# A change to a kernel

A Trainium2 kernel in Tile. Each change is traced through the code before it is run; then its result is given, and at the end why.

## The inputs

From the reference program:

~~~python
D_MODEL = 2048
BATCH = 1
SEQ = 512
DEPTH = 1
CHUNK = 64
EPS = 1e-6
MIN_FORGET = 1e-30
A_VAL = 128
A_KEY = 128
A_VW = D_MODEL // 2
A_HEADS = A_VW // A_VAL
A_KW = A_HEADS * A_KEY
B_WIDTH = D_MODEL // 2
B_WINDOWS = (2, 4, 8, 16)
B_GROUPS = len(B_WINDOWS)
B_GW = B_WIDTH // B_GROUPS
IN_SIZES = (A_KW, A_KW, A_VW, A_VW, B_WIDTH, B_WIDTH, D_MODEL, D_MODEL)
IN_COLS = sum(IN_SIZES)
IN_SPLITS = [int(v) for v in np.cumsum(IN_SIZES)[:-1]]
kernel_name = "hybrid_hgrn2_pool_gated_trunk"
_drawn_inputs = setup_inputs
def setup_inputs(seed: int = 0) -> dict:
    key = jax.random.key(seed)
    ks = jax.random.split(key, 16)
    nrm = jax.random.normal
    f32 = jnp.float32
    return {
        "x": nrm(ks[0], (BATCH, SEQ, D_MODEL), f32),
        "c": nrm(ks[1], (BATCH, D_MODEL), f32),
        "w_ada": nrm(ks[2], (DEPTH, D_MODEL, 3 * D_MODEL), f32) * (0.5 * D_MODEL ** -0.5),
        "b_ada": nrm(ks[3], (DEPTH, 3 * D_MODEL), f32) * 0.02,
        "norm_pre": 1.0 + 0.1 * nrm(ks[4], (DEPTH, D_MODEL), f32),
        "norm_post": 1.0 + 0.1 * nrm(ks[5], (DEPTH, D_MODEL), f32),
        "w_in": nrm(ks[6], (DEPTH, D_MODEL, IN_COLS), f32) * D_MODEL ** -0.5,
        "lower_bounds": nrm(ks[7], (DEPTH, A_KW), f32),
        "hgrn_norm": 1.0 + 0.1 * nrm(ks[8], (DEPTH, A_VW), f32),
        "pool_w": nrm(ks[9], (DEPTH, B_GROUPS, B_GW, B_GW), f32) * B_GW ** -0.5,
        "pool_scale": 1.0 + 0.1 * nrm(ks[10], (DEPTH, B_WIDTH), f32),
        "w_proj_a": nrm(ks[11], (DEPTH, A_VW, D_MODEL), f32) * A_VW ** -0.5,
        "w_proj_b": nrm(ks[12], (DEPTH, B_WIDTH, D_MODEL), f32) * B_WIDTH ** -0.5,
        "w_out": nrm(ks[13], (DEPTH, D_MODEL, D_MODEL), f32) * D_MODEL ** -0.5,
    }
def setup_inputs(seed=0):
    import zlib
    import numpy as np
    out = dict(_drawn_inputs(seed))
    spreads = {}
    factors = {}
    for name, (base, spread) in spreads.items():
        noise = np.random.default_rng([zlib.crc32(name.encode()), seed]).standard_normal(out[name].shape)
        drawn = base * np.exp(spread * noise) if base else spread * noise
        out[name] = __import__('jax').numpy.asarray(drawn.astype(out[name].dtype))
    for name, factor in factors.items():
        out[name] = (out[name] * factor).astype(out[name].dtype)
    return out
~~~

## The kernel

This version passes the check below. Parts that the changes do not touch are left out, as marked.

~~~python
from contextlib import ExitStack, nullcontext
from itertools import cycle
import concourse.bass as bass
import concourse.tile as tile
from concourse import mybir
from concourse.masks import make_identity
from concourse._compat import with_exitstack
F32 = mybir.dt.float32
F32R = mybir.dt.float32r
I32 = mybir.dt.int32
AF = mybir.ActivationFunctionType
ALU = mybir.AluOpType
P = 128
D = 2048
S = 512
KT = D // P
TT = S // P
NH = 8
EPS = 1e-6
MIN_FORGET = 1e-30
CH = 64
LN_SPLIT = 2.0**50
ZA_AT = 2
GATE_PER = 6
D0, D1, D2, D3, D4, D5, D6 = 21, 11, 13, 10, 6, 5, 6
WINDOWS = (2, 4, 8, 16)
OFF_Q, OFF_F, OFF_V, OFF_ZA = 0, 1024, 2048, 3072
OFF_VB, OFF_ZB, OFF_GA, OFF_GB = 4096, 5120, 6144, 8192
@with_exitstack
def trunk(ctx, tc, x, c, w_ada, b_ada, norm_pre, norm_post, w_in, lower_bounds, hgrn_norm,
          pool_w, pool_scale, w_proj_a, w_proj_b, w_out, out):
    nc = tc.nc
    x, w_ada, w_in, out = x[0], w_ada[0], w_in[0], out[0]
    pool_w, w_proj_a, w_proj_b, w_out = pool_w[0], w_proj_a[0], w_proj_b[0], w_out[0]
    const = ctx.enter_context(tc.tile_pool(name="const", bufs=1))
    act = ctx.enter_context(tc.tile_pool(name="act", bufs=1))
    ring = ctx.enter_context(tc.tile_pool(name="ring", bufs=1))
    small = ctx.enter_context(tc.tile_pool(name="small", bufs=2))
    dram = ctx.enter_context(tc.tile_pool(name="dram", bufs=1, space=bass.MemoryType.DRAM))
    ps = ctx.enter_context(tc.tile_pool(name="ps", bufs=4, space=bass.MemoryType.PSUM))
    stage1 = ctx.enter_context(ExitStack())
    p1 = stage1.enter_context(tc.tile_pool(name="p1", bufs=1, space=bass.MemoryType.PSUM))
    def t_h(name, dt=F32R):
        return act.tile([P, S], dt, tag="h", bufs=32, name=name)
    def t_s(name, dt=F32):
        return act.tile([P, S], dt, tag="s", bufs=32, name=name)
    def t_w(name, n=S, dt=F32):
        return act.tile([P, 544], dt, tag="w", bufs=10, name=name)[:, :n]
    def t_ps(name):
        return ps.tile([P, S], F32, tag="ps", name=name)
    def t_p1(tag, name, bufs=1):
        return p1.tile([P, S], F32, tag=tag, bufs=bufs, name=name)
    def t_pg(name):
        return pg.tile([P, S], F32, tag="pg", name=name)
    last_load = [None]
    def load(dst, src):
        if last_load[0] is None:
            d = nc.sync.dma_start(dst, src)
        else:
            with tc.issue_after(last_load[0]):
                d = nc.sync.dma_start(dst, src)
        last_load[0] = ins_of(d)
    last_hi, last_w = [None], [None]
    turn = cycle((0, 1))
    def ins_of(d):
        return getattr(d, "ins", d)
    in_order, last_mm = [False], [None]
    def matmul(o, lhsT, rhs, start, stop):
        if in_order[0] and last_mm[0] is not None:
            with tc.issue_after(last_mm[0]):
                d = nc.tensor.matmul(o, lhsT, rhs, start=start, stop=stop)
        else:
            d = nc.tensor.matmul(o, lhsT, rhs, start=start, stop=stop)
        last_mm[0] = ins_of(d)
    def transpose(o, src):
        with tc.issue_after(last_mm[0]):
            last_mm[0] = ins_of(nc.tensor.transpose(o, src, ident))
    steps, wait, heads_done, late = [], [0], [], []
    def tick(n=1):
        wait[0] -= n
        while steps and wait[0] <= 0:
            try:
                wait[0] += next(steps[0])
            except StopIteration:
                steps.pop(0)
        if not steps:
            wait[0] = 0
    def finish_heads(n):
        while steps and len(heads_done) < n:
            tick(1)
    ident = const.tile([P, P], F32, name="ident")
    make_identity(nc, ident)
    ones_f = t_w("ones_f", P)
    nc.vector.memset(ones_f, 1.0)
    ones = const.tile([P, 1], F32, name="ones")
    nc.vector.memset(ones, 1.0)
    ones_v = const.tile([P, P], F32R, name="ones_v")
    nc.vector.tensor_scalar(ones_v, ones_f, 1.0 / P, None, op0=ALU.mult)
    eps_t = const.tile([P, 1], F32, name="eps_t")
    nc.vector.memset(eps_t, EPS)
    scan_mask = const.tile([P, S], F32, name="scan_mask")
    nc.vector.memset(scan_mask, 1.0)
    nc.vector.memset(scan_mask.rearrange("p (c t) -> p c t", t=CH)[:, :, 0:1], 0.0)
    inv_pos = const.tile([P, 16], F32, name="inv_pos")
    for i in range(16):
        nc.gpsimd.memset(inv_pos[:, i:i + 1], 1.0 / (i + 1))
    def band_mask(name, step, lo, hi, m, nb, alloc=lambda name, n: const.tile([P, n], F32, name=name)):
        t = alloc(name, nb * m)
        nc.gpsimd.memset(t, 1.0)
        v = t.rearrange("p (b r) -> p b r", r=m)
        nc.gpsimd.affine_select(out=v, in_=v, compare_op=ALU.is_ge, fill=0.0, base=-lo,
                                pattern=[[-step, nb], [0, m]], channel_multiplier=1)
        nc.gpsimd.affine_select(out=v, in_=v, compare_op=ALU.is_ge, fill=0.0, base=hi,
                                pattern=[[step, nb], [0, m]], channel_multiplier=-1)
        return t
    masks = {m: [band_mask(f"mask_{m}_{i}", 4 * m, i * m, i * m + m - 1, (3 - i) * m, P // (4 * m)) for i in range(3)]
             for m in (2, 8)}
    mask_pair = const.tile([P, P], F32, name="mask_pair")
    for i in range(2):
        nc.gpsimd.tensor_copy(mask_pair.rearrange("p (b two) -> p b two", two=2)[:, :, i], band_mask(f"mask_pair_{i}", 2, 0, i, 1, CH, t_w))
    vec_in = const.tile([96, P], F32, name="vec_in")
    R_C, R_NP, R_SH, R_SC, R_LB, R_HN, R_PS, NR = 0, 16, 32, 48, 64, 72, 80, 88
    for r0, r1, src in (
        (R_C, R_NP, c), (R_NP, R_SH, norm_pre), (R_SH, R_LB, b_ada[:, 0:2 * D]),
        (R_LB, R_HN, lower_bounds), (R_HN, R_PS, hgrn_norm), (R_PS, NR, pool_scale),
    ):
        nc.scalar.dma_start(vec_in[r0:r1, :], src.rearrange("o (r p) -> (o r) p", p=P))
    def w_piece(name, src, k0, nk, c0, n, eng=None):
        raw = ring.tile([P, nk, n], F32, tag="raw", bufs=4, name=f"{name}_raw")
        load(raw, src[k0 * P:(k0 + nk) * P, c0:c0 + n].rearrange("(k p) n -> p k n", p=P))
        hi = ring.tile([P, nk, n], F32R, tag="whi", bufs=4, name=f"{name}_hi")
        lo = ring.tile([P, nk, n], F32R, tag="wlo", bufs=4, name=f"{name}_lo")
        last_w[0] = ins_of(nc.scalar.copy(hi, raw))
        (eng or (nc.gpsimd if steps and next(turn) else nc.vector)).tensor_sub(lo, raw, hi.bitcast(F32))
        return hi, lo
    def split(name, src, alloc, eng=None):
        hi, lo = alloc(f"{name}_hi", F32R), alloc(f"{name}_lo", F32R)
        last_hi[0] = ins_of(nc.scalar.copy(hi, src))
        (eng or nc.vector).tensor_sub(lo, src, hi.bitcast(F32))
        return hi, lo
    def mm3(o, wh, wl, xh, xl, first, last):
        matmul(o, wh, xh, first, False)
        matmul(o, wh, xl, False, False)
        matmul(o, wl, xh, False, last)
        if in_order[0]:
            tick()
    vp = t_p1("mod", "vec_ps")
    nc.tensor.transpose(vp[:, :NR], vec_in[:NR, :], ident[:NR, :NR])
    vec = const.tile([P, NR], F32, name="vec")
    nc.vector.tensor_copy(vec, vp[:, :NR])
    c_act = const.tile([P, KT], F32, name="c_act")
    c_done = nc.scalar.activation(c_act, vec[:, R_C:R_NP], AF.Silu)
    ada_acc, last_row = {}, [None]
    def ada(k0, rows):
        for k in rows:
            a = (t_h if k0 < 8 else t_s)(f"ada_{k0}_{k}", F32)
            load(a.rearrange("p (s n) -> p s n", s=2),
                 w_ada[k * P:(k + 1) * P, 0:2 * D].rearrange("p (s n) -> p s n", s=2)[:, :, k0 * P:(k0 + 2) * P])
            if k < 2:
                ada_acc[k0, k] = t_p1("acc", f"ada_acc_{k0}_{k}", 2)
            acc = ada_acc[k0, k % 2]
            if k0 == 0 and k % 2 == 0 and k < 13:
                matmul(spin, ident, a, True, True)
            if k < 2:
                last_row[0] = ins_of(nc.vector.tensor_scalar(acc, a, c_act[:, k:k + 1], None, op0=ALU.mult))
            else:
                o = ada_acc[k0] = t_w(f"ada_sum_{k0}") if k == KT - 1 else acc
                last_row[0] = ins_of(nc.vector.scalar_tensor_tensor(o, a, c_act[:, k:k + 1], acc, op0=ALU.mult, op1=ALU.add))
            if k == KT - 1:
                nc.vector.tensor_add(o, o, ada_acc[k0, 0])
    xq = [[t_s(f"x_{t}_{j}") for j in range(4)] for t in range(TT)]
    for t in range(TT):
        for j in range(4):
            load(xq[t][j], x[t * P:(t + 1) * P, j * S:(j + 1) * S])
    spin = t_p1("mod", "spin")
    in_order[0] = True
    ada(0, range(0, 3))
    def rsqrt_of(v, tag, r):
        r0 = small.tile([P, 1], F32, tag=f"{tag}_r", name=f"{tag}_r")
        y = small.tile([P, 1], F32, tag=f"{tag}_y", name=f"{tag}_y")
        nc.scalar.activation(r0, v, AF.Sqrt)
        nc.vector.reciprocal(r0, r0)
        nc.vector.scalar_tensor_tensor(y, r0, r0, v, op0=ALU.mult, op1=ALU.mult)
        nc.vector.tensor_scalar(y, y, -0.5, 1.5, op0=ALU.mult, op1=ALU.add)
        nc.vector.tensor_mul(r, r0, y)
    g_base = const.tile([P, KT], F32, name="g_base")
    nc.vector.scalar_tensor_tensor(g_base, vec[:, R_SC:R_LB], 1.0, vec[:, R_NP:R_SH], op0=ALU.add, op1=ALU.mult)
    warm = small.tile([P, 1], F32, tag="warm", name="warm")
    with tc.issue_after(ins_of(c_done)):
        sqrt_ready = nc.scalar.activation(warm, ones, AF.Sqrt)
    ssx = const.tile([P, TT, 4], F32, name="ssx")
    rx, rx_v, rx_y = (const.tile([P, TT], F32, name=f"rx{n}") for n in ("", "_v", "_y"))
    diag = [const.tile([P, P], F32, name=f"diag_{t}") for t in range(TT)]
    with tc.high_priority():
        for t in range(TT):
            for j in range(4):
                junk = t_w(f"junk_{t}_{j}")
                with tc.issue_after(ins_of(sqrt_ready)):
                    nc.scalar.activation(junk, xq[t][j], AF.Square, accum_out=ssx[:, t, j:j + 1])
        with tc.issue_after(last_row[0]):
            nc.vector.reduce_sum(rx_v, ssx, axis=mybir.AxisListType.X)
            rx_var = nc.vector.tensor_scalar(rx_v, rx_v, 1.0 / D, EPS, op0=ALU.mult, op1=ALU.add)
        nc.scalar.activation(rx, rx_v, AF.Sqrt)
        with tc.issue_after(ins_of(rx_var)):
            ada(0, range(3, 5))
        with tc.issue_after(last_row[0]):
            nc.vector.reciprocal(rx, rx)
            nc.vector.tensor_mul(rx_y, rx, rx)
            nc.vector.tensor_mul(rx_y, rx_y, rx_v)
            nc.vector.tensor_scalar(rx_y, rx_y, -0.5, 1.5, op0=ALU.mult, op1=ALU.add)
            rx_done = nc.vector.tensor_mul(rx, rx, rx_y)
        for t in range(TT):
            nc.scalar.activation(diag[t], ident, AF.Copy, scale=rx[:, t:t + 1])
        with tc.issue_after(ins_of(rx_done)):
            ada(0, range(5, KT))
    hh, hl = [None] * KT, [None] * KT
    def make_h(k0):
        acc = ada_acc[k0]
        mp = t_p1("mod", f"mod_ps_{k0}")
        sh = const.tile([P, 2], F32, name=f"sh_{k0}")
        g = const.tile([P, 2], F32, name=f"g_{k0}")
        for r in range(2):
            for i in (2 + r, r):
                matmul(mp[:, i:i + 1], acc[:, i * P:(i + 1) * P], ones, True, True)
        with tc.high_priority():
            for r in range(2):
                k = k0 + r
                nc.scalar.activation(g[:, r:r + 1], mp[:, 2 + r:3 + r], AF.Identity,
                                     scale=vec[:, R_NP + k:R_NP + k + 1], bias=g_base[:, k:k + 1])
                nc.scalar.activation(sh[:, r:r + 1], mp[:, r:r + 1], AF.Identity, bias=vec[:, R_SH + k:R_SH + k + 1])
        for r in range(2):
            yield
            k = k0 + r
            tp = t_p1("xT", f"xT_{k}")
            for t in range(TT):
                o, xs = tp[:, t * P:(t + 1) * P], xq[t][k // 4][:, (k % 4) * P:(k % 4 + 1) * P]
                if k < 4:
                    matmul(o, xs, diag[t], True, True)
                else:
                    transpose(o, xs)
            with tc.high_priority():
                hh[k], hl[k], hf = t_h(f"h_{k}_hi"), t_h(f"h_{k}_lo"), t_w(f"hf_{k}")
                nc.scalar.activation(hh[k], tp, AF.Identity, scale=g[:, r:r + 1], bias=sh[:, r:r + 1])
                last_hi[0] = ins_of(nc.scalar.activation(hf, tp, AF.Identity, scale=g[:, r:r + 1], bias=sh[:, r:r + 1]))
                nc.gpsimd.tensor_sub(hl[k], hf, hh[k].bitcast(F32))
    def cols(name, src, k0, nk, c0, xh, xl, outs, k_first, k_last, eng=None):
        cols_mm(w_piece(name, src, k0, nk, c0, P * len(outs), eng), k0, nk, xh, xl, outs, k_first, k_last)
    def cols_mm(w, k0, nk, xh, xl, outs, k_first, k_last):
        wh, wl = w
        for m, o in enumerate(outs):
            for r in range(nk):
                k = k0 + r
                mm3(o, wh[:, r, m * P:(m + 1) * P], wl[:, r, m * P:(m + 1) * P],
                    xh[k], xl[k], k == k_first, k == k_last)
    def proj2(name, src, nk, c0, xh, xl, outs):
        for k0 in range(0, nk, 4):
            cols(f"{name}_{k0}", src, k0, 4, c0, xh, xl, outs, 0, nk - 1)
    def in2(name, c0):
        outs = [t_ps(f"{name}_ps0"), t_ps(f"{name}_ps1")]
        proj2(name, w_in, KT, c0, hh, hl, outs)
        return outs
    a_raw, q_t, v_t = [None] * NH, [None] * NH, [[None] * TT for _ in range(2)]
    def evac_f(h, p):
        a_raw[h] = t_s(f"a_{h}")
        nc.scalar.copy(a_raw[h], p)
    def evac_q(h, p):
        q_t[h] = t_s(f"q_{h}")
        nc.scalar.activation(q_t[h], p, AF.Silu)
    def v_half(i):
        outs = [t_ps(f"v_{i}_ps{t}") for t in range(TT)]
        for k0 in range(0, KT, 2):
            wh, wl = w_piece(f"v_{i}_{k0}", w_in, k0, 2, OFF_V + i * S, S)
            for r in range(2):
                k = k0 + r
                for t in range(TT):
                    sl = slice(t * P, (t + 1) * P)
                    matmul(outs[t], hh[k][:, sl], wh[:, r], k == 0, False)
                    matmul(outs[t], hh[k][:, sl], wl[:, r], False, False)
                    matmul(outs[t], hl[k][:, sl], wh[:, r], False, k == KT - 1)
                    tick()
        for t in range(TT):
            v_t[i][t] = t_s(f"v_{i}_{t}")
            if t % 2:
                nc.scalar.copy(v_t[i][t], outs[t])
            else:
                nc.vector.tensor_copy(v_t[i][t], outs[t])
    y_dram = [dram.tile([NH, P, S], F32, name="ya_dram"), dram.tile([NH, P, S], F32, name="yb_dram")]
    sz_a = [None] * NH
    o_sb = [None] * NH
    def hgrn(h):
# ... lines 291 to 293 left out
        kk = t_w(f"k_{h}")
        nc.scalar.activation(kk, a_raw[h], AF.Sigmoid, scale=-1.0)
        nc.vector.tensor_scalar(kk, kk, oml_h, None, op0=ALU.mult)
        nc.vector.tensor_scalar(sg, sg, oml_h, lb_h, op0=ALU.mult, op1=ALU.add)
        nc.vector.tensor_scalar(sg, sg, MIN_FORGET, None, op0=ALU.max)
        l1 = t_w(f"l1_{h}")
        nc.vector.tensor_scalar(l1, sg, 1.0 / LN_SPLIT, None, op0=ALU.min)
        nc.vector.tensor_scalar(sg, sg, 1.0 / LN_SPLIT, None, op0=ALU.max)
        nc.scalar.activation(l1, l1, AF.Ln, scale=LN_SPLIT)
        nc.scalar.activation(sg, sg, AF.Ln)
        nc.vector.tensor_add(l1, l1, sg)
        v2 = lambda t: t.rearrange("p (b two) -> p b two", two=2)
        kp, qp = t_w(f"kp_{h}"), t_w(f"qp_{h}")
        nc.scalar.activation(v2(kp)[:, :, 0], v2(l1)[:, :, 1], AF.Exp, scale=0.5)
# ... lines 308 to 312 left out
        L = sg
# ... lines 314 to 317 left out
        def quarter_operands(m):
            nb = P // (4 * m)
            E = t_w(f"E_{h}_{m}")
# ... lines 321 to 368 left out
        E = t_w(f"E_{h}_{m}")
# ... lines 370 to 376 left out
        T = Lc[:, :, CH - 1]
        R = t_w(f"R_{h}")
        nc.vector.tensor_sub(R.rearrange("p (c t) -> p c t", t=CH), Lc[:, :, CH - 1:CH].to_broadcast([P, 8, CH]), Lc)
        nc.scalar.activation(R, R, AF.Exp)
        G = small.tile([P, 2, 8], F32, tag="G", name=f"G_{h}")
# ... lines 382 to 393 left out
        A = t_w(f"A_{h}")
# ... lines 395 to 399 left out
        def scaled(dst, src, c0, g):
            nc.vector.tensor_mul(dst.rearrange("p (c t) -> p c t", t=CH),
                                 src[:, c0 * CH:c0 * CH + dst.shape[1]].rearrange("p (c t) -> p c t", t=CH),
                                 G[:, g, c0:c0 + dst.shape[1] // CH].unsqueeze(2).to_broadcast([P, dst.shape[1] // CH, CH]))
        X, Y = t_w(f"X_{h}"), t_w(f"Y_{h}")
# ... lines 405 to 428 left out
        V = [v_t[h // 4][t][:, (h % 4) * P:(h % 4 + 1) * P] for t in range(TT)]
# ... lines 430 to 432 left out
        st = t_w(f"state_{h}_sb", P)
# ... lines 434 to 452 left out
        nc.scalar.activation(sq, ms, AF.Sqrt, bias=eps_t)
        def scale():
            nc.vector.reciprocal(sq, sq)
            nc.vector.tensor_mul(o, o, sq)
            o_sb[h] = o
            heads_done.append(h)
# ... lines 459 to 461 left out
    def gate_a(h, p):
        sz = t_w(f"sza_{h}")
        nc.scalar.activation(sz, p, AF.Silu)
        sz_a[h] = sz
    def finish_a(h):
        y = o_sb[h]
        nc.vector.scalar_tensor_tensor(y, y, vec[:, R_HN + h:R_HN + h + 1], sz_a[h], op0=ALU.mult, op1=ALU.mult)
        nc.gpsimd.dma_start(y_dram[0][h], y)
    pooled = [None] * NH
    def pool_tile(i, p):
        w = WINDOWS[i // 2]
        v = t_w(f"vb_{i}", 528)
        nc.vector.memset(v[:, 0:16], 0.0)
        nc.scalar.copy(v[:, 16:528], p)
        cur, n, lo = v, 1, 0
        while n < w:
            nxt = t_w(f"vb_{i}_{n}", 528)
            lo += n
            nc.vector.tensor_add(nxt[:, lo:528], cur[:, lo:528], cur[:, lo - n:528 - n])
            cur, n = nxt, 2 * n
        if w > 1:
            nc.vector.scalar_tensor_tensor(cur[:, 16:16 + w - 1], cur[:, 16:16 + w - 1], float(w),
                                           inv_pos[:, 0:w - 1], op0=ALU.mult, op1=ALU.mult)
        pl = t_w(f"pl_{i}")
        nc.vector.scalar_tensor_tensor(pl, cur[:, 16:528], 1.0 / w, v[:, 16:528], op0=ALU.mult, op1=ALU.subtract)
        pooled[i] = split(f"pl_{i}", pl, t_s)
    def pool_group(gi, zp):
        hi, lo = w_piece(f"pw_{gi}", pool_w[gi], 0, 2, 0, 256)
        for m in range(2):
            i = 2 * gi + m
# ... lines 492 to 494 left out
            for k in range(2):
                ph, pl = pooled[2 * gi + k]
                mm3(mx, hi[:, k, m * P:(m + 1) * P], lo[:, k, m * P:(m + 1) * P], ph, pl, k == 0, k == 1)
            y = t_w(f"yb_{i}")
            nc.vector.scalar_tensor_tensor(y, mx, vec[:, R_PS + i:R_PS + i + 1], sz, op0=ALU.mult, op1=ALU.mult)
            nc.gpsimd.dma_start(y_dram[1][i], y)
    gate = [None] * 4
    def gate_rows(j, k):
        if k == 0:
            gate[j] = t_w(f"gate_{j}")
        t = t_w(f"gw_{j}_{k}")
        load(t, w_ada[k * P:(k + 1) * P, 2 * D + j * S:2 * D + (j + 1) * S])
        if k == 0:
            nc.vector.tensor_scalar(gate[j], t, c_act[:, 0:1], None, op0=ALU.mult)
        else:
            nc.vector.scalar_tensor_tensor(gate[j], t, c_act[:, k:k + 1], gate[j], op0=ALU.mult, op1=ALU.add)
    def gate_finish(j):
        acc = gate[j]
        br = t_w(f"bg_{j}")
        load(br[0:1, :], b_ada[:, 2 * D + j * S:2 * D + (j + 1) * S])
        nc.vector.tensor_add(acc[0:1, :], acc[0:1, :], br[0:1, :])
        np_b = t_w(f"npost_{j}")
        load(np_b, norm_post[:, j * S:(j + 1) * S].to_broadcast([P, S]))
        gp = t_pg(f"gate_ps_{j}")
        hi, lo = split(f"gate_{j}", acc, lambda name, dt: t_w(name, S, dt))
        matmul(gp, ones_v, hi, True, False)
        matmul(gp, ones_v, lo, False, True)
        nc.vector.scalar_tensor_tensor(acc, gp, float(P), np_b, op0=ALU.mult, op1=ALU.mult)
    SETS = {"A": OFF_F, "B": OFF_F + S, "C": OFF_Q}
    gp = nc.gpsimd
    saved, last_sum = {n: [None] * 4 for n in SETS}, [None]
    def spill(name, outs):
        for i, p in enumerate(outs):
            if saved[name][i] is None:
                saved[name][i] = t_s(f"saved_{name}_{i}")
                nc.scalar.copy(saved[name][i], p)
            else:
                last_sum[0] = nc.vector.tensor_add(saved[name][i], p, saved[name][i])
    def x_scale(j):
        for t in range(TT):
            nc.scalar.activation(xq[t][j], xq[t][j], AF.Copy, scale=rx[:, t:t + 1])
    runs = [("A", 0), ("B", 0), ("C", 0, 2), ("A", 2), ("B", 2, 4), ("C", 4), ("A", 4, 6), ("B", 6), ("C", 6, 8),
            ("A", 8, 10), ("B", 8, 10), ("C", 10, 12), ("A", 12, 14), ("B", 12, 14), ("C", 14)]
    chunks = [(r[0], k0, r[1], r[-1] + 1) for r in runs for k0 in r[1:]]
    needs = {}
    for n, ch in enumerate(chunks):
        needs.setdefault(ch[1], n)
    ada_before = {n: [] for n in range(len(chunks) + 1)}
    for k0 in range(2, KT, 2):
        first, last = (needs[k0 - 2] if k0 > 2 else 1) + 1, needs[k0]
        for k in range(KT):
            ada_before[first + k * (last + 1 - first) // KT].append((k0, k))
    AHEAD = 2
    ws, w_ins = [], None
    def next_w():
        n = len(ws)
        for k0, k in ada_before[n] if n < len(chunks) else ():
            with tc.issue_after(ins_of(rx_done)):
                ada(k0, (k,))
        if n < len(chunks):
            name, k0 = chunks[n][:2]
            ws.append((w_piece(f"{name}_{k0}", w_in, k0, 2, SETS[name], S, gp), last_w[0]))
    scale_at = {2: 1, 6: 2, 10: 3}
    for n in range(AHEAD):
        next_w()
    for _ in make_h(0):
        pass
    h_steps = {2: (12, 16, 24), 4: (12, 16, 24)}
    p = None
    for n, (name, k0, k_first, k_last) in enumerate(chunks):
        next_w()
        w, w_ins = ws[n]
        if k0 == k_first:
            p = [t_ps(f"g0_{n}_{i}") for i in range(4)]
        k_next = chunks[n + 1][1] if n + 1 < len(chunks) else 0
        coming, at, done = None, (), 0
        if needs[k_next] == n + 1:
            coming, at = make_h(k_next), h_steps.get(k_next, (0, 4, 16))
        for m, o in enumerate(p):
            for r in range(2):
                k = k0 + r
                while at and done >= at[0]:
                    next(coming, None)
                    at = at[1:]
                mm3(o, w[0][:, r, m * P:(m + 1) * P], w[1][:, r, m * P:(m + 1) * P], hh[k], hl[k], k == k_first, k == k_last)
                done += 3
        for _ in at:
            next(coming, None)
        if k_next in scale_at and coming is not None:
            with tc.issue_after(last_hi[0]):
                x_scale(scale_at[k_next])
        if k0 + 1 == k_last:
            spill(name, p)
    for i in range(4):
        a_raw[i], a_raw[4 + i] = saved["A"][i], saved["B"][i]
        q_t[i] = saved["C"][i]
        nc.scalar.activation(q_t[i], q_t[i], AF.Silu)
    last_add = last_sum[0]
    stage1.close()
    pg = ctx.enter_context(tc.tile_pool(name="pg", bufs=4, space=bass.MemoryType.PSUM, reuse_waits="tile"))
    lb_raw = vec[:, R_LB:R_HN]
    lb = const.tile([P, NH], F32, name="lb")
    oml = const.tile([P, NH], F32, name="oml")
    lb_e = const.tile([P, NH], F32, name="lb_e")
    lb_r = const.tile([P, NH], F32, name="lb_r")
    lb_m = const.tile([P, NH], F32, name="lb_m")
    with tc.issue_after(ins_of(last_add)):
        nc.vector.tensor_copy(lb_m, lb_raw)
    nc.vector.tensor_sub(lb_e, lb_raw, lb_m)
    nc.scalar.activation(lb_e, lb_e, AF.Exp)
    nc.vector.reciprocal(lb_r, lb_e)
    nc.vector.tensor_mul(lb_e, lb_e, lb_r)
    nc.vector.tensor_sub(lb, lb_e, lb_e)
    nc.vector.tensor_scalar(oml, lb, -1.0, 1.0, op0=ALU.mult, op1=ALU.add)
    v_half(0)
    steps += [hgrn(h) for h in range(4)]
# ... lines 611 to 615 left out
    for gi in range(4):
# ... lines 617 to 619 left out
        pool_group(gi, o2)
    sig = [[None] * KT, [None] * KT]
    for b, off in ((0, OFF_GA), (1, OFF_GB)):
        for m in range(0, KT, 2):
            if (b, m) == (0, ZA_AT):
                for h in range(0, NH, 2):
# ... lines 626 to 631 left out
            if (b, m) == (0, ZA_AT + 2):
                finish_heads(NH)
                finish_a(6); finish_a(7)
            first = ZA_AT // 2 + 2
            step = b * KT // 2 + m // 2 - first
            for i in range(max(0, step * GATE_PER), min(4 * KT, (step + 1) * GATE_PER)):
                gate_rows(i // KT, i % KT)
                if i % KT == KT - 1:
                    gate_finish(i // KT)
            for r in range(2):
                sig[b][m + r] = t_s(f"sig{b}_{m + r}")
                nc.scalar.activation(sig[b][m + r], o2[r], AF.Sigmoid)
    yh, yl = [[None] * NH, [None] * NH], [[None] * NH, [None] * NH]
    for b in range(2):
        for k in range(NH):
            y = t_w(f"y{b}_{k}")
            nc.gpsimd.dma_start(y, y_dram[b][k])
            yh[b][k], yl[b][k] = split(f"y{b}_{k}", y, t_h)
    mh, ml = [None] * KT, [None] * KT
    for m in range(0, KT, 2):
        pa = [t_ps(f"pa_{m}"), t_ps(f"pa_{m + 1}")]
        proj2(f"pa{m}", w_proj_a, NH, m * P, yh[0], yl[0], pa)
        pb = [t_pg(f"pb_{m}"), t_pg(f"pb_{m + 1}")]
        proj2(f"pb{m}", w_proj_b, NH, m * P, yh[1], yl[1], pb)
        for r in range(2):
# ... lines 657 to 660 left out
            nc.vector.tensor_add(mg, sa, sb)
            mh[m + r], ml[m + r] = split(f"m_{m + r}", mg, t_s)
    og = [[None] * 4 for _ in range(TT)]
    xr = [[None] * 4 for _ in range(TT)]
    ss = [const.tile([P, 4], F32, name=f"ss_{t}") for t in range(TT)]
    ms3 = [const.tile([P, 1], F32, name=f"ms3_{t}") for t in range(TT)]
    def out_cols(j, split_k, done):
        alloc = t_ps if j % 2 == 0 else t_pg
        outs = [alloc(f"out_{j}_{t}") for t in range(TT)]
        def mm(t, k, r, w):
            sl = slice(t * P, (t + 1) * P)
            matmul(outs[t], mh[k][:, sl], w[0][:, r], k == 0, False)
            matmul(outs[t], mh[k][:, sl], w[1][:, r], False, False)
            matmul(outs[t], ml[k][:, sl], w[0][:, r], False, k == KT - 1)
# ... lines 675 to 690 left out
    def first_sums(t):
        nc.vector.reduce_sum(ms3[t], ss[t][:, 0:3], axis=mybir.AxisListType.X)
        nc.vector.tensor_scalar(ms3[t], ms3[t], 1.0 / D, EPS, op0=ALU.mult, op1=ALU.add)
    def finish(t):
        v = small.tile([P, 1], F32, tag="ro_v", name=f"ro_v_{t}")
        nc.vector.scalar_tensor_tensor(v, ss[t][:, 3:4], 1.0 / D, ms3[t], op0=ALU.mult, op1=ALU.add)
        ro = small.tile([P, 1], F32, tag="ro", name=f"ro_{t}")
        rsqrt_of(v, "ro", ro)
        for j in range(4):
            nc.vector.scalar_tensor_tensor(og[t][j], og[t][j], ro, xr[t][j], op0=ALU.mult, op1=ALU.add)
            (nc.scalar if j % 2 else nc.sync).dma_start(out[t * P:(t + 1) * P, j * S:(j + 1) * S], og[t][j])
# ... lines 702 to 708 left out
_INS = ["x", "c", "w_ada", "b_ada", "norm_pre", "norm_post", "w_in", "lower_bounds", "hgrn_norm",
        "pool_w", "pool_scale", "w_proj_a", "w_proj_b", "w_out"]
_OUTS = [((1, 512, 2048), "float32")]
def kernel(**inputs):
# ... lines 713 to 718 left out
    arrays, args = {}, []
    for name in _INS:
        a = _np.ascontiguousarray(inputs[name])
        arrays[f"in_{name}_dram"] = a
        args.append(nc.dram_tensor(f"in_{name}_dram", a.shape, _mybir.dt.from_np(a.dtype), kind="ExternalInput").ap())
    for i, (shape, dtype) in enumerate(_OUTS):
        dt = _mybir.dt.from_np(_np.dtype(dtype))
        args.append(nc.dram_tensor(f"out_{i}_dram", shape, dt, kind="ExternalOutput").ap())
# ... lines 727 to 732 left out
~~~

## The check

Each version is built for the chip and then run in the instruction-level simulator with its race detector on. The run must end, and the outputs must be finite and agree with the reference within bounds. A version can fail by a data race, a semaphore race, a deadlock, NaN or inf, wrong values, a read of memory that it has not written, or a refusal by the build. The simulator fills memory that was never written with NaN and refuses most reads of bytes that still belong to an earlier tile. Tile gives a tile its slot at its first write; tiles of one tag take their slots in the order in which the code first writes them, while other ready work may be reordered; a deadlock over slots is found when the kernel is built. The race detector takes semaphore waits and drains, with what follows from them, as order. Queue order serves between TensorE's matmuls and transposes, except in the row-tile case below; on another engine it does not order a compute instruction's write after an earlier compute instruction's read, whatever the distance. It also counts as data races, when nothing orders them, two engines on one PSUM bank and 32-partition quadrant, reads included; two matmuls from different row tiles of one tiling mode into one bank and quadrant; and two Pool instructions in which different Q7 cores both read or both write the same 16 partitions, the cores being counted from each operand's start partition. A wait on an engine's compute instruction covers its earlier compute instructions. Most reads of SBUF or PSUM bytes last written under another tensor's name are refused, padding included.

## Change 1, to the kernel above

~~~diff
--- before.py
+++ after.py
@@ -75,6 +75,12 @@
     def transpose(o, src):
         with tc.issue_after(last_mm[0]):
             last_mm[0] = ins_of(nc.tensor.transpose(o, src, ident))
+    chains = {}
+    def then(engine, f, *args, **kw):
+        with tc.issue_after(chains[engine]) if engine in chains else nullcontext():
+            d = f(*args, **kw)
+        chains[engine] = ins_of(d)
+        return d
     steps, wait, heads_done, late = [], [0], [], []
     def tick(n=1):
         wait[0] -= n
@@ -150,31 +156,38 @@
     nc.vector.tensor_copy(vec, vp[:, :NR])
     c_act = const.tile([P, KT], F32, name="c_act")
     c_done = nc.scalar.activation(c_act, vec[:, R_C:R_NP], AF.Silu)
-    ada_acc, last_row = {}, [None]
-    def ada(k0, rows):
+    ada_acc = {}
+    ada_row = {}
+    def ada_load(k0, k):
+        a = ada_row[k0, k] = (t_h if k0 < 8 else t_s)(f"ada_{k0}_{k}", F32)
+        load(a.rearrange("p (s n) -> p s n", s=2),
+             w_ada[k * P:(k + 1) * P, 0:2 * D].rearrange("p (s n) -> p s n", s=2)[:, :, k0 * P:(k0 + 2) * P])
+    def ada_sum(k0, k):
+        a, cs = ada_row.pop((k0, k)), c_act[:, k:k + 1]
+        if k < 2:
+            ada_acc[k0, k] = t_p1("acc", f"ada_acc_{k0}_{k}", 2)
+        acc = ada_acc[k0, k % 2]
+        if k < 2:
+            then("DVE", nc.vector.tensor_scalar, acc, a, cs, None, op0=ALU.mult)
+        else:
+            o = ada_acc[k0] = t_w(f"ada_sum_{k0}") if k == KT - 1 else acc
+            then("DVE", nc.vector.scalar_tensor_tensor, o, a, cs, acc, op0=ALU.mult, op1=ALU.add)
+        if k == KT - 1:
+            then("DVE", nc.vector.tensor_add, o, o, ada_acc[k0, 0])
+    def ada_first(rows):
         for k in rows:
-            a = (t_h if k0 < 8 else t_s)(f"ada_{k0}_{k}", F32)
-            load(a.rearrange("p (s n) -> p s n", s=2),
-                 w_ada[k * P:(k + 1) * P, 0:2 * D].rearrange("p (s n) -> p s n", s=2)[:, :, k0 * P:(k0 + 2) * P])
-            if k < 2:
-                ada_acc[k0, k] = t_p1("acc", f"ada_acc_{k0}_{k}", 2)
-            acc = ada_acc[k0, k % 2]
-            if k0 == 0 and k % 2 == 0 and k < 13:
-                matmul(spin, ident, a, True, True)
-            if k < 2:
-                last_row[0] = ins_of(nc.vector.tensor_scalar(acc, a, c_act[:, k:k + 1], None, op0=ALU.mult))
-            else:
-                o = ada_acc[k0] = t_w(f"ada_sum_{k0}") if k == KT - 1 else acc
-                last_row[0] = ins_of(nc.vector.scalar_tensor_tensor(o, a, c_act[:, k:k + 1], acc, op0=ALU.mult, op1=ALU.add))
-            if k == KT - 1:
-                nc.vector.tensor_add(o, o, ada_acc[k0, 0])
+            if k % 2 == 0 and k < 13:
+                matmul(spin, ident, ada_row[0, k], True, True)
+            ada_sum(0, k)
     xq = [[t_s(f"x_{t}_{j}") for j in range(4)] for t in range(TT)]
     for t in range(TT):
         for j in range(4):
             load(xq[t][j], x[t * P:(t + 1) * P, j * S:(j + 1) * S])
     spin = t_p1("mod", "spin")
     in_order[0] = True
-    ada(0, range(0, 3))
+    for k in range(KT):
+        ada_load(0, k)
+    ada_first(range(0, 3))
     def rsqrt_of(v, tag, r):
         r0 = small.tile([P, 1], F32, tag=f"{tag}_r", name=f"{tag}_r")
         y = small.tile([P, 1], F32, tag=f"{tag}_y", name=f"{tag}_y")
@@ -197,52 +210,50 @@
                 junk = t_w(f"junk_{t}_{j}")
                 with tc.issue_after(ins_of(sqrt_ready)):
                     nc.scalar.activation(junk, xq[t][j], AF.Square, accum_out=ssx[:, t, j:j + 1])
-        with tc.issue_after(last_row[0]):
-            nc.vector.reduce_sum(rx_v, ssx, axis=mybir.AxisListType.X)
-            rx_var = nc.vector.tensor_scalar(rx_v, rx_v, 1.0 / D, EPS, op0=ALU.mult, op1=ALU.add)
-        nc.scalar.activation(rx, rx_v, AF.Sqrt)
-        with tc.issue_after(ins_of(rx_var)):
-            ada(0, range(3, 5))
-        with tc.issue_after(last_row[0]):
-            nc.vector.reciprocal(rx, rx)
-            nc.vector.tensor_mul(rx_y, rx, rx)
-            nc.vector.tensor_mul(rx_y, rx_y, rx_v)
-            nc.vector.tensor_scalar(rx_y, rx_y, -0.5, 1.5, op0=ALU.mult, op1=ALU.add)
-            rx_done = nc.vector.tensor_mul(rx, rx, rx_y)
+        then("DVE", nc.vector.reduce_sum, rx_v, ssx, axis=mybir.AxisListType.X)
+        then("DVE", nc.vector.tensor_scalar, rx_v, rx_v, 1.0 / D, EPS, op0=ALU.mult, op1=ALU.add)
+        then("ACT", nc.scalar.activation, rx, rx_v, AF.Sqrt)
+        ada_first(range(3, 5))
+        then("DVE", nc.vector.reciprocal, rx, rx)
+        then("DVE", nc.vector.tensor_mul, rx_y, rx, rx)
+        then("DVE", nc.vector.tensor_mul, rx_y, rx_y, rx_v)
+        then("DVE", nc.vector.tensor_scalar, rx_y, rx_y, -0.5, 1.5, op0=ALU.mult, op1=ALU.add)
+        then("DVE", nc.vector.tensor_mul, rx, rx, rx_y)
         for t in range(TT):
-            nc.scalar.activation(diag[t], ident, AF.Copy, scale=rx[:, t:t + 1])
-        with tc.issue_after(ins_of(rx_done)):
-            ada(0, range(5, KT))
+            then("ACT", nc.scalar.activation, diag[t], ident, AF.Copy, scale=rx[:, t:t + 1])
+    ada_first(range(5, KT))
     hh, hl = [None] * KT, [None] * KT
-    def make_h(k0):
-        acc = ada_acc[k0]
+    def turned(k):
+        tp = t_p1("xT", f"xT_{k}")
+        for t in range(TT):
+            o, xs = tp[:, t * P:(t + 1) * P], xq[t][k // 4][:, (k % 4) * P:(k % 4 + 1) * P]
+            if k < 4:
+                matmul(o, xs, diag[t], True, True)
+            else:
+                transpose(o, xs)
+        return tp
+    def make_h(k0, between=lambda: None):
+        acc, tp = ada_acc[k0], turned(0) if k0 == 0 else None
+        between()
         mp = t_p1("mod", f"mod_ps_{k0}")
         sh = const.tile([P, 2], F32, name=f"sh_{k0}")
         g = const.tile([P, 2], F32, name=f"g_{k0}")
         for r in range(2):
             for i in (2 + r, r):
                 matmul(mp[:, i:i + 1], acc[:, i * P:(i + 1) * P], ones, True, True)
-        with tc.high_priority():
-            for r in range(2):
-                k = k0 + r
-                nc.scalar.activation(g[:, r:r + 1], mp[:, 2 + r:3 + r], AF.Identity,
-                                     scale=vec[:, R_NP + k:R_NP + k + 1], bias=g_base[:, k:k + 1])
-                nc.scalar.activation(sh[:, r:r + 1], mp[:, r:r + 1], AF.Identity, bias=vec[:, R_SH + k:R_SH + k + 1])
         for r in range(2):
             yield
             k = k0 + r
-            tp = t_p1("xT", f"xT_{k}")
-            for t in range(TT):
-                o, xs = tp[:, t * P:(t + 1) * P], xq[t][k // 4][:, (k % 4) * P:(k % 4 + 1) * P]
-                if k < 4:
-                    matmul(o, xs, diag[t], True, True)
-                else:
-                    transpose(o, xs)
-            with tc.high_priority():
-                hh[k], hl[k], hf = t_h(f"h_{k}_hi"), t_h(f"h_{k}_lo"), t_w(f"hf_{k}")
-                nc.scalar.activation(hh[k], tp, AF.Identity, scale=g[:, r:r + 1], bias=sh[:, r:r + 1])
-                last_hi[0] = ins_of(nc.scalar.activation(hf, tp, AF.Identity, scale=g[:, r:r + 1], bias=sh[:, r:r + 1]))
-                nc.gpsimd.tensor_sub(hl[k], hf, hh[k].bitcast(F32))
+            if k:
+                tp = turned(k)
+            hh[k], hl[k], hf = t_h(f"h_{k}_hi"), t_h(f"h_{k}_lo"), t_w(f"hf_{k}")
+            gr, sr = g[:, r:r + 1], sh[:, r:r + 1]
+            then("ACT", nc.scalar.activation, gr, mp[:, 2 + r:3 + r], AF.Identity,
+                 scale=vec[:, R_NP + k:R_NP + k + 1], bias=g_base[:, k:k + 1])
+            then("ACT", nc.scalar.activation, sr, mp[:, r:r + 1], AF.Identity, bias=vec[:, R_SH + k:R_SH + k + 1])
+            then("ACT", nc.scalar.activation, hh[k], tp, AF.Identity, scale=gr, bias=sr)
+            then("ACT", nc.scalar.activation, hf, tp, AF.Identity, scale=gr, bias=sr)
+            then("POOL", nc.gpsimd.tensor_sub, hl[k], hf, hh[k].bitcast(F32))
     def cols(name, src, k0, nk, c0, xh, xl, outs, k_first, k_last, eng=None):
         cols_mm(w_piece(name, src, k0, nk, c0, P * len(outs), eng), k0, nk, xh, xl, outs, k_first, k_last)
     def cols_mm(w, k0, nk, xh, xl, outs, k_first, k_last):
@@ -522,74 +533,143 @@
         nc.vector.scalar_tensor_tensor(acc, gp, float(P), np_b, op0=ALU.mult, op1=ALU.mult)
     SETS = {"A": OFF_F, "B": OFF_F + S, "C": OFF_Q}
     gp = nc.gpsimd
-    saved, last_sum = {n: [None] * 4 for n in SETS}, [None]
-    def spill(name, outs):
-        for i, p in enumerate(outs):
-            if saved[name][i] is None:
-                saved[name][i] = t_s(f"saved_{name}_{i}")
-                nc.scalar.copy(saved[name][i], p)
-            else:
-                last_sum[0] = nc.vector.tensor_add(saved[name][i], p, saved[name][i])
-    def x_scale(j):
-        for t in range(TT):
-            nc.scalar.activation(xq[t][j], xq[t][j], AF.Copy, scale=rx[:, t:t + 1])
+    saved = {n: [None] * 4 for n in SETS}
     runs = [("A", 0), ("B", 0), ("C", 0, 2), ("A", 2), ("B", 2, 4), ("C", 4), ("A", 4, 6), ("B", 6), ("C", 6, 8),
             ("A", 8, 10), ("B", 8, 10), ("C", 10, 12), ("A", 12, 14), ("B", 12, 14), ("C", 14)]
     chunks = [(r[0], k0, r[1], r[-1] + 1) for r in runs for k0 in r[1:]]
     needs = {}
     for n, ch in enumerate(chunks):
         needs.setdefault(ch[1], n)
-    ada_before = {n: [] for n in range(len(chunks) + 1)}
+    LOAD, LAND, LEAD = 3.0, 24.0, 6.0
+    plan = []
+    def at(time, f, *args):
+        plan.append((time, len(plan), f, args))
+    seq = [("w", 0), ("w", 1)]
     for k0 in range(2, KT, 2):
         first, last = (needs[k0 - 2] if k0 > 2 else 1) + 1, needs[k0]
-        for k in range(KT):
-            ada_before[first + k * (last + 1 - first) // KT].append((k0, k))
-    AHEAD = 2
-    ws, w_ins = [], None
-    def next_w():
-        n = len(ws)
-        for k0, k in ada_before[n] if n < len(chunks) else ():
-            with tc.issue_after(ins_of(rx_done)):
-                ada(k0, (k,))
-        if n < len(chunks):
-            name, k0 = chunks[n][:2]
-            ws.append((w_piece(f"{name}_{k0}", w_in, k0, 2, SETS[name], S, gp), last_w[0]))
+        rows = [("row", k0, k) for k in range(KT)]
+        for n in range(first, last + 1):
+            cut = KT * (n + 1 - first) // (last + 1 - first) - KT * (n - first) // (last + 1 - first)
+            seq += rows[:cut] + [("w", n)]
+            rows = rows[cut:]
+    seq += [("w", n) for n in range(needs[KT - 2] + 1, len(chunks))]
+    land = -12.0
+    ws = [None] * len(chunks)
+    def w_load(n):
+        name, k0 = chunks[n][:2]
+        raw = ring.tile([P, 2, S], F32, tag="raw", bufs=4, name=f"{name}_{k0}_raw")
+        load(raw, w_in[k0 * P:(k0 + 2) * P, SETS[name]:SETS[name] + S].rearrange("(k p) n -> p k n", p=P))
+        ws[n] = raw
+    def w_split(n):
+        name, k0 = chunks[n][:2]
+        hi = ring.tile([P, 2, S], F32R, tag="whi", bufs=4, name=f"{name}_{k0}_hi")
+        lo = ring.tile([P, 2, S], F32R, tag="wlo", bufs=4, name=f"{name}_{k0}_lo")
+        then("ACT", nc.scalar.copy, hi, ws[n])
+        then("POOL", gp.tensor_sub, lo, ws[n], hi.bitcast(F32))
+        ws[n] = hi, lo
+    start, t = [], 0.0
+    for n in range(len(chunks)):
+        start.append(t)
+        t += 24 + (8 if n + 1 < len(chunks) and needs[chunks[n + 1][1]] == n + 1 else 0)
+    need_by = lambda k0: start[needs[k0] - 1] - 4
+    split_at = []
+    for it in seq:
+        if it[0] == "w":
+            n = it[1]
+            land = max(land, split_at[n - 4] + LAND if n >= 4 else land) + 2 * LOAD
+            split_at.append(max(land, start[n - 3] + 2 if n >= 4 else land))
+            at(land - LAND, w_load, n)
+            at(split_at[n], w_split, n)
+        else:
+            land += LOAD
+            at(land - LAND, ada_load, *it[1:])
+            at(min(land + LEAD, need_by(it[1]) - 3 * (KT - 1 - it[2])), ada_sum, *it[1:])
+    def spill(name, i, p):
+        if saved[name][i] is None:
+            saved[name][i] = t_s(f"saved_{name}_{i}")
+            then("ACT", nc.scalar.copy, saved[name][i], p)
+        else:
+            then("DVE", nc.vector.tensor_add, saved[name][i], p, saved[name][i])
+    def x_scale(j, t):
+        then("ACT", nc.scalar.activation, xq[t][j], xq[t][j], AF.Copy, scale=rx[:, t:t + 1])
+    coming, outs = [None], [None] * 4
+    def h_begin(k0):
+        coming[0] = make_h(k0)
+        next(coming[0])
+    def h_step():
+        next(coming[0], None)
+    def part(n, m, ks):
+        name, k0, k_first, k_last = chunks[n]
+        if outs[m] is None:
+            outs[m] = t_ps(f"g0_{n}_{m}")
+        for k in ks:
+            sl = slice(m * P, (m + 1) * P)
+            mm3(outs[m], ws[n][0][:, k - k0, sl], ws[n][1][:, k - k0, sl], hh[k], hl[k], k == k_first, k == k_last)
+    def part_hi(n):
+        name, k0, k_first, k_last = chunks[n]
+        for m in range(4):
+            if outs[m] is None:
+                outs[m] = t_ps(f"g0_{n}_{m}")
+            sl = slice(m * P, (m + 1) * P)
+            matmul(outs[m], ws[n][0][:, 0, sl], hh[k0], k0 == k_first, False)
+            matmul(outs[m], ws[n][1][:, 0, sl], hh[k0], False, False)
+    def part_lo(n):
+        k0 = chunks[n][1]
+        for m in range(4):
+            matmul(outs[m], ws[n][0][:, 0, m * P:(m + 1) * P], hl[k0], False, False)
+    def end(n, m):
+        spill(chunks[n][0], m, outs[m])
+        outs[m] = None
     scale_at = {2: 1, 6: 2, 10: 3}
-    for n in range(AHEAD):
-        next_w()
-    for _ in make_h(0):
-        pass
-    h_steps = {2: (12, 16, 24), 4: (12, 16, 24)}
-    p = None
     for n, (name, k0, k_first, k_last) in enumerate(chunks):
-        next_w()
-        w, w_ins = ws[n]
-        if k0 == k_first:
-            p = [t_ps(f"g0_{n}_{i}") for i in range(4)]
-        k_next = chunks[n + 1][1] if n + 1 < len(chunks) else 0
-        coming, at, done = None, (), 0
-        if needs[k_next] == n + 1:
-            coming, at = make_h(k_next), h_steps.get(k_next, (0, 4, 16))
-        for m, o in enumerate(p):
-            for r in range(2):
-                k = k0 + r
-                while at and done >= at[0]:
-                    next(coming, None)
-                    at = at[1:]
-                mm3(o, w[0][:, r, m * P:(m + 1) * P], w[1][:, r, m * P:(m + 1) * P], hh[k], hl[k], k == k_first, k == k_last)
-                done += 3
-        for _ in at:
-            next(coming, None)
-        if k_next in scale_at and coming is not None:
-            with tc.issue_after(last_hi[0]):
-                x_scale(scale_at[k_next])
-        if k0 + 1 == k_last:
-            spill(name, p)
+        t, fresh, ends = start[n], needs[k0] == n, k0 + 1 == k_last
+        k_next = chunks[n + 1][1] if n + 1 < len(chunks) else None
+        ahead = k_next is not None and needs[k_next] == n + 1
+        marks = [0, 6, 18] if not fresh else [0, 8, 15] if n else [12, 15, 21]
+        steps1 = [(h_begin, k_next), (h_step,), (h_step,)] if ahead else []
+        parts = []
+        if fresh:
+            parts += [(8, part_hi, n)]
+            if n == 0:
+                parts += [(0, h_step)]
+            parts += [(4, part_lo, n)] + [(3, part, n, m, (k0 + 1,)) for m in range(4)]
+        else:
+            parts += [(6, part, n, m, (k0, k0 + 1)) for m in range(4)]
+        done, m_done = 0, 0
+        for size, f, *args in parts:
+            while steps1 and done >= marks[0]:
+                at(t, *steps1.pop(0))
+                marks.pop(0)
+                t += 8 / 3
+            at(t, f, *args)
+            t += size
+            done += size
+            if f is part and ends:
+                at(t + 0.5, end, n, args[1])
+        for st in steps1:
+            at(t, *st)
+            t += 8 / 3
+        if ahead and k_next in scale_at:
+            for tt in range(TT):
+                at(t + 6 + 4 * tt, x_scale, scale_at[k_next], tt)
+    for time, _, f, args in sorted(plan, key=lambda e: e[:2]):
+        if time < 0:
+            f(*args)
+    idle = t_ps("idle")
+    def spin_on():
+        for i in range(2):
+            matmul(idle, ident, xq[i][3], True, True)
+    coming[0] = make_h(0, spin_on)
+    next(coming[0])
+    spin_on()
+    next(coming[0])
+    for time, _, f, args in sorted(plan, key=lambda e: e[:2]):
+        if time >= 0:
+            f(*args)
     for i in range(4):
         a_raw[i], a_raw[4 + i] = saved["A"][i], saved["B"][i]
         q_t[i] = saved["C"][i]
         nc.scalar.activation(q_t[i], q_t[i], AF.Silu)
-    last_add = last_sum[0]
     stage1.close()
     pg = ctx.enter_context(tc.tile_pool(name="pg", bufs=4, space=bass.MemoryType.PSUM, reuse_waits="tile"))
     lb_raw = vec[:, R_LB:R_HN]
@@ -598,7 +678,7 @@
     lb_e = const.tile([P, NH], F32, name="lb_e")
     lb_r = const.tile([P, NH], F32, name="lb_r")
     lb_m = const.tile([P, NH], F32, name="lb_m")
-    with tc.issue_after(ins_of(last_add)):
+    with tc.issue_after(chains["DVE"]):
         nc.vector.tensor_copy(lb_m, lb_raw)
     nc.vector.tensor_sub(lb_e, lb_raw, lb_m)
     nc.scalar.activation(lb_e, lb_e, AF.Exp)
~~~

### Trace

1. Hunks in order.
 - `then(engine, f, ...)` puts each call behind the previous chained one on "DVE", "ACT" or "POOL".
 - `ada` is split into `ada_load` (tags h, s), `ada_sum` (PSUM tag acc, 2 slots; tag w) and `ada_first` (the `spin` matmuls).
 - All 16 rows of set 0 load before the first sum; the rx chain uses `then`.
 - `turned` (tag xT) and `make_h(k0, between)` replace the old generator; g/sh are computed per r.
 - The chunk loop becomes `plan`: `w_load`, `w_split`, `part`, `part_hi`, `part_lo`, `end`, `x_scale`, sorted by time. A PSUM tile `idle` joins tag ps.
 - `lb_m` is queued behind `chains["DVE"]`.

2. Chunk table. The 24 chunks are 0 A0, 1 B0, 2 C0, 3 C2, 4 A2, 5 B2, 6 B4, 7 C4, 8 A4, 9 A6, 10 B6, 11 C6, 12 C8, 13 A8, 14 A10, 15 B8, 16 B10, 17 C10, 18 C12, 19 A12, 20 A14, 21 B12, 22 B14, 23 C14. `needs` is 0:0, 2:3, 4:6, 6:9, 8:12, 10:14, 12:18, 14:20. Chunks 2, 5, 8, 11, 13, 17 and 19 take 32 units, the others 24. Starts are 0, 24, 48, 80, 104, 128, 160, 184, 208, 240, 264, 288, 320, 344, 376, 400, 424, 448, 480, 504, 536, 560, 584, 608.

3. Is every row loaded in code before its sum pops it? Row (2,0) has land 3: load at -21, sum at min(9, 44-45) = -1. Row (2,7): load 0, sum 20. Row (2,15): land 54, load 30, sum 44. Row (4,15): land 120, load 96, sum 124. Later sets have more slack: (8,15) loads at 228 and sums at 258. `h_begin` for 2 is at 48 and for 4 at 128, after 44 and 124. `ada_acc[k0]` is therefore the finished sum each time.

4. Do sums of two sets interleave over the two acc slots? Both arms of the `min` rise with k. Between sets the deadline arm rises too: set 10 opens at 340-45 = 295 against 284 for set 8, and set 14 at 455 against 444. The sets stay sequential; `ada_acc[k0, 0]` and `ada_acc[k0, 1]` are last read by rows 14 and 15 and the add. Two slots suffice.

5. Weight ring, four slots each of raw, whi, wlo. w0 loads at -30 and splits at -6; w1 -24 and 0; w2 6 and 30; w3 36 and 60; w4 57 and 81. The raw load of n comes at or after `split_at[n-4] + 6`, so its slot's readers are earlier in code. The split of n is at `start[n-3] + 2` or later, after the last part of n-4. Late ones: w17 378, w18 402, w19 426, w20 450, w21 482, w22 506, w23 538, all before starts 448, 480, 504, 536, 560, 584, 608. w1's split and `part_hi(0)` are both at 0; w1 has its own use at 24. Every part finds `ws[n]` as a pair.

6. Does tag h (32) ever need a slot whose release comes later in code? Before `make_h(0)` there are 16 rows of set 0, already summed, and 7 rows of set 2. Set 6 rows end at 192 with 12 h tiles live and about ten rows. From set 8 on rows go to s, so the final 32 h tiles fit exactly.

7. Tag s (32) is tighter, since rows now stay live between load and sum. At time 171, xq columns 1 to 3 hold 12 slots (column 0 ended with `turned(3)` near 71) and saved holds 12, leaving 8. Set 8 loads at 171, 174, 177, 180, 183, 192, 195, 198, then 201. That ninth load ties with the sum of row 0, 195+6 = 201.

8. Which goes first at 201? `key=lambda e: e[:2]` breaks ties by plan index, and row 0's sum was appended earlier. So the sum precedes the load: 8 live. At 204 the same happens for row 1. The third batch loads at 213 to 228: at 219 rows 5 to 12 are live, 8 again, and at 222 row 5's sum (216+6) precedes row 13's load. Column 1 ends near 231 with `turned(7)`, giving 12 slots; set 10 starts at 237 with rows alive 30 units, ten or so. No overflow, by a margin of zero.

9. Can the chains close a cycle otherwise? Each `then`, `matmul` and `load` edge points to earlier code, and by steps 4 to 8 the slot releases of tags acc, raw, whi, wlo, h and s are earlier in code as well. Nothing found points forward, so likely no cycle forms in the printed part.

10. PSUM. p1 holds mod 1, acc 2, xT 1; ps holds 4: eight banks. `idle` takes a ps slot and four `g0_0_m` follow; its last access is the second `spin_on`, before them in code, so the fourth output can reuse it. It is written by start/stop matmuls and never read. Its operands are `ident` and `xq[0..1][3]`, loaded long before; `x_scale(3)` writes them at 382 or later.

11. Output bookkeeping. `end(n, m)` is at part end + 0.5, so `end(n,3)` falls at `start[n+1] + 0.5`, in some chunks after the next chunk's first part. Would a fresh chunk's `part_hi` then write the old `outs[3]`? Fresh chunks 3, 6, 9, 12, 14, 18, 20 follow 2, 5, 8, 11, 13, 17, 19, none of which ends. Otherwise the next chunk begins with m=0, whose end came earlier; chunk 1's m=3 comes at 42, after 24.5. No mixing.

12. Accumulation flags. In chunk 0 `part_hi` starts each bank once with wh·hh, adds wl·hh; `part_lo` adds wh·hl; `part` for k=1 adds three products and stops. In chunk 14, `k0 == k_first` is 10 == 8, false, so it continues the banks. By the Trainium skill's PSUM page the first_mm clear covers its whole bank; each group here owns a bank. All six products per chunk are present.

13. `make_h(0, spin_on)`: the first `next` runs `turned(0)`, `spin_on` and mod matmuls; the second makes h_0; the planned `h_step` at 8 makes h_1 before `part` for k=1 at 12. `part_lo` reads hl[0], written. For later sets, marks 0, 6, 18 give begin and two steps before the fresh chunk. mp stays live until r=1 and the next mod tile comes a set later; xT is freed by hf before the next `turned`.

14. Scaling of x: column 1 at 86 to 98, before k=4 transposes near 136; column 2 at 246 to 258, before k=8 near 296; column 3 at 382 to 394, before k=12 near 456. Each column is scaled once and columns read through `diag` are unscaled.

15. Removed names include `ada`, `last_row`, `rx_var`, `rx_done`, `last_sum`, `last_add`, `ada_before`, `next_w`, `w_ins`. Printed uses are all replaced; lines left out in the kernel cannot be checked for them. Chained calls keep legal operands: Pool reads only SBUF (hf, hh, raw, hi), and DVE takes one PSUM input in `spill` and in row sums. The last `tensor_add` of the sums reads o in tag w and one PSUM acc.

16. Weighing: no fault was found. The riskiest new access is the set-8 row load at 201 into tag s with all 32 slots occupied until row 0's sum; the tie break on `len(plan)` closes it. The forecast is a pass, with remaining doubt over scheduling around that zero margin and unseen lines.

Verdict before the run: it passes the check (chance of passing: 86 in 100).

### Result

The version passed the check. It also gave the right result on a Trainium2 chip.

## Why change 1 passed

A near version deadlocked:

~~~text
DeadlockException: Deadlock detected!
Tile G_2_3219 (needed by I-3220, InstMemset from kernel.py::393) is waiting for a slot of tag 'G' of pool 'small' (bufs=2); all of that tag's slots are held by G_0_2287, G_1_2742.
Tile B_12_hi_1539 (needed by I-1541, InstTensorCopy from kernel.py::81) is waiting for a slot of tag 'whi' of pool 'ring' (bufs=4); all of that tag's slots are held by A_12_hi_1469, A_14_hi_1528, C_10_hi_1355, C_12_hi_1394.
Tile xT_13_1578 (needed by I-1579, InstMatmult from kernel.py::77) is waiting for a slot of tag 'xT' of pool 'p1' (bufs=1); all of that tag's slots are held by xT_12_1543.
[cut]
~~~

From that version to this one:

~~~diff
--- before.py
+++ after.py
@@ -573,10 +573,15 @@
         t += 24 + (8 if n + 1 < len(chunks) and needs[chunks[n + 1][1]] == n + 1 else 0)
     need_by = lambda k0: start[needs[k0] - 1] - 4
+    split_at = []
     for it in seq:
-        land += LOAD * (2 if it[0] == "w" else 1)
-        at(land - LAND, w_load if it[0] == "w" else ada_load, *it[1:])
         if it[0] == "w":
-            at(min(land, start[max(it[1] - 1, 0)]), w_split, it[1])
+            n = it[1]
+            land = max(land, split_at[n - 4] + LAND if n >= 4 else land) + 2 * LOAD
+            split_at.append(max(land, start[n - 3] + 2 if n >= 4 else land))
+            at(land - LAND, w_load, n)
+            at(split_at[n], w_split, n)
         else:
+            land += LOAD
+            at(land - LAND, ada_load, *it[1:])
             at(min(land + LEAD, need_by(it[1]) - 3 * (KT - 1 - it[2])), ada_sum, *it[1:])
     def spill(name, i, p):
~~~

The easiest place to break is the four-slot `whi` ring. `w_split` for chunk n writes a slot last read by chunk n-4, and `then("ACT", ...)` puts later activations behind that copy.

This version uses `split_at.append(max(land, start[n - 3] + 2 if n >= 4 else land))`, so the split follows every part of n-4. For chunk 21 (B_12) that is 480+2 = 482, after chunk 17 (C_10) ends at 480.

The near version used `min(land, start[max(it[1] - 1, 0)])`: min(456, 536) = 456, inside chunk 17 (448 to 480). The message shows B_12_hi waiting while C_10, C_12, A_12 and A_14 hold the slots.

The code closes the circle. The B_12_hi copy waits for C_10's last part. That part stands in the `matmul` chain behind the transposes into xT_13 (about 471). Those need the single xT slot, held by xT_12 (about 457), whose readers stand behind the copy in the ACT chain. The xT_13 line of the message fits; the G_2 wait is likely a consequence.

The deciding rule, slots given at first write in code order, comes from the statement of the check and is borne out by the message.

The trace in hindsight. The forecast was right. Step 5 decided it: its late splits 378, 402, 426, 450, 482, 506, 538 recount correctly, and each follows the last part of chunk n-4. Step 16 ranked the tag `s` tie at 201 as riskiest; its count, 12 xq + 12 saved + 8 rows = 32, holds, and the pass settles it, but the near version failed in the ring of step 5. Step 9 named no ACT-to-TensorE circle; it rested on slot releases being earlier in code, which steps 4 to 8 support for the tags they count. Doubts over left-out uses of removed names and over the builder's scheduling are settled by the pass.

To carry over. When a kernel's issue order is generated from computed times and chained per engine, check for each ring tile that its first write is placed after the last reader of the tile one ring-length back, late entries included, where a load-paced clock runs ahead of the compute clock.
